# A change to a kernel

A Trainium2 kernel in raw Bass. Each change is traced through the code before it is run; then its result is given, and at the end why.

## The inputs

From the reference program:

~~~python
D_MODEL = 1024
BATCH = 1
SEQ = 256
DEPTH = 1
D_MIX = D_MODEL
ATTN_HEADS = 8
HEAD_DIM = 64
D_ATTN = ATTN_HEADS * HEAD_DIM
CONV_GROUPS = 8
D_CONV = D_MIX - D_ATTN
CONV_WIDTH = 3
IDX_HEADS = 8
IDX_DIM = 64
MAX_TOPK = 256
Q_BLOCK = 128
PEER_HEADS = 8
PEER_KEYS = 128
PEER_EXPERTS = PEER_KEYS * PEER_KEYS
PEER_HALF = 128
PEER_QDIM = 2 * PEER_HALF
PEER_TOPK = 16
EPS = 1e-6
SPLITS = [D_ATTN, D_ATTN, D_ATTN, D_CONV, D_CONV, D_CONV, IDX_HEADS * IDX_DIM, IDX_DIM, IDX_HEADS]
D_IN = sum(SPLITS)
GRID_W = 64
CTX_LEN = 256
RET_HEADS = 4
RET_DK = 256
RET_DV = 512
RET_CHUNK = 128
FOURIER_GROUPS = 4
FOURIER_DG = 256
D_FF = 2816
ROPE_BASE = 10000.0
N_MOD = 9
RET_QK = RET_HEADS * RET_DK
RET_V = RET_HEADS * RET_DV
FOURIER_W = FOURIER_GROUPS * FOURIER_DG
IN_COLS = 2 * RET_QK + 2 * RET_V + FOURIER_W + 2 * D_MODEL
_drawn_inputs = setup_inputs
def setup_inputs(seed=0):
    out = dict(first_inputs(seed))
    for name, value in second_inputs(seed + 1).items():
        if name != "x":
            out[name + "_2"] = value
    return out
def setup_inputs(seed=0):
    import zlib
    import numpy as np
    out = dict(_drawn_inputs(seed))
    spreads = {}
    factors = {'norm2_w': 3.5,
     'q_norm_w': 8.0,
     'k_norm_w': 8.0,
     'conv_b': 8.0,
     'attn_out_norm_w': 3.962,
     'conv_out_norm_w': 4.451,
     'c_ctx_2': 5.199,
     'b_ada_2': 3.814,
     'norm_ffn1_2': 8.0,
     'norm_mix_2': 8.0,
     'decay_bwd_2': 21.36,
     'ret_gn_w_2': 26.01,
     'norm_ffn2_2': 30.93,
     'norm_final_2': 7.905}
    for name, (base, spread) in spreads.items():
        noise = np.random.default_rng([zlib.crc32(name.encode()), seed]).standard_normal(out[name].shape)
        drawn = base * np.exp(spread * noise) if base else spread * noise
        out[name] = __import__('jax').numpy.asarray(drawn.astype(out[name].dtype))
    for name, factor in factors.items():
        out[name] = (out[name] * factor).astype(out[name].dtype)
    return out
~~~

## The kernel

This version passes the check below. Parts that the changes do not touch are left out, as marked.

~~~python
from contextlib import ExitStack
import numpy as np
import concourse.bass as bass
from concourse import mybir
ALU = mybir.AluOpType
ACT = mybir.ActivationFunctionType
F32 = mybir.dt.float32
F32R = mybir.dt.float32r
U32 = mybir.dt.uint32
AX_X = mybir.AxisListType.X
P = 128
D = 1024
KD = D // P
L = 256
NT = L // P
EPS = 1e-6
BANKS = 8
BANK = 512
HEADS, HD = 8, 64
ATT = HEADS * HD
KA = ATT // P
TOPK = L // 4
PH, PK, PSEL = 8, 128, 16
EXPERTS = PK * PK
SLOTS = PH * PSEL
ATT_SCALE = HD ** -0.5
IDX_SCALE = (64 ** -0.5) * (8 ** -0.5)
FILL, TAKEN = -3.0e38, -3.2e38
MASKED = -1.0e30
RH, DK, DV = 4, 256, 512
# ... lines 31 to 34 left out
SLAB = 4096
SPLIT_RING = 3
PIECES = 4
PIECE = SLAB // PIECES
GBUF = 8
# ... lines 40 to 45 stand in the diff
          ("norm_ffn1_2", 8), ("norm_mix_2", 8), ("ret_gn_w_2", 16), ("norm_ffn2_2", 8), ("norm_final_2", 8),
          ("decay", 8)]
EARLY = [("ident", P), ("pair", P), ("causal", NT * L), ("iota16", PSEL), ("age", 2 * NT)]
LATE_DECAY = 2 * NT * L * 2
LATE_DFT = 2 * 2 * 256
# ... lines 51 to 58 left out
PARAM_AT, PARAM_W = offsets(PARAMS)
EARLY_AT, EARLY_W = offsets(EARLY)
def shape_constants():
# ... lines 62 to 66 left out
    early = np.concatenate([np.eye(P, dtype=np.float32), pair, causal.reshape(P, -1), iota16, age.reshape(P, -1)], 1)
# ... lines 68 to 74 left out
    row, col = (tok // 64).astype(np.float32), (tok % 64).astype(np.float32)
    turn = np.concatenate([inv[:, None] * row[None, :], inv[:, None] * col[None, :]], 0).astype(np.float32)
    rope = np.concatenate([np.cos(turn), np.sin(turn)], 1).astype(np.float32)
    xi = np.broadcast_to(np.concatenate([tok + 1, L - tok]).astype(np.float32), (P, 2 * L))
# ... lines 79 to 109 left out
def program(nc, dram, out):
# ... lines 111 to 115 left out
    first_pieces = sum(p[0] < second_at for p in pieces)
    with ExitStack() as ctx:
# ... lines 118 to 123 left out
        def sem(name):
            if name not in sems:
                sems[name] = ctx.enter_context(nc.semaphore(name))
            return sems[name]
        psum = ctx.enter_context(nc.psum_tensor("psum", [P, BANKS, BANK], F32))
        ring, ring_r = twin("ring", RING * SLAB)
        x_t = sb("x_t", KD * L)[:].rearrange("p (k t) -> p k t", k=KD)
        h_words, h_words_r = twin("h_t", KD * L)
        h_t, h_lo = (t[:].rearrange("p (k t) -> p k t", k=KD) for t in (h_words, h_words_r))
        prm = sb("prm", PARAM_W)
        early = sb("early", EARLY_W)
# ... lines 135 to 137 left out
        mod2_v = mod2[:].rearrange("p (m k s) -> p m k s", m=9, s=2)
        cols = sb("cols", 160)
        rstd = sb("rstd", L)
        arena, arena_r = twin("arena", 27648)
        upper_1 = nc.alloc_sbuf_tensor_at("upper_1", [P, PIECES * PIECE], F32R, offset=nc.sbuf_base - 4 * 27648)
        small, small_r = twin("small", 2600)
# ... lines 144 to 146 left out
        place = sb("place", SLOTS, U32)
        def param(name):
            at, w = PARAM_AT[name]
            return prm[:, at:at + w]
# ... lines 151 to 153 left out
        ident = const("ident")
# ... lines 155 to 159 left out
        lg = cols[:, 104:112]
        lg_e, lg_z, lg_z2, lg_s = (cols[:, 112 + 8 * i:120 + 8 * i] for i in range(4))
        fade = cols[:, 144:160]
# ... lines 163 to 166 left out
        F0, G0 = 5120, 11264
# ... lines 168 to 187 left out
        subkeys = arena[:, G0 + 9984:G0 + 12032].rearrange("p (h n) -> p h n", h=2 * PH)
        mod_row = small[0:1, 1536:2560].rearrange("p (a n) -> p a n", a=2)
        y_att = arena[:, F0 + 5120:F0 + 6144].rearrange("p (j t) -> p j t", j=KA)
        pq_t = arena[:, G0:G0 + 4096].rearrange("p (h t) -> p h t", h=2 * PH)
        key_s = arena[:, F0:F0 + 4096].rearrange("p (t h n) -> p t h n", t=NT, h=2 * PH)
        combo = arena[:, F0 + 4096:F0 + 6144].rearrange("p (h n) -> p h n", h=PH)
        pick = h_t
        rows = [arena[:, G0 + i * ROW:G0 + (i + 1) * ROW] for i in range(GBUF)]
        top_v = small[:, 0:256].rearrange("p (h n) -> p h n", h=2 * PH)
        top_i = small[:, 256:512].rearrange("p (h n) -> p h n", h=2 * PH)
        best = small[:, 512:768].rearrange("p (t h n) -> p t h n", t=NT, h=PH)
        half_i = small[:, 768:1024]
        half_id = small[:, 1024:1280]
        id_f = small[:, 1280:1408]
        hsum = small[:, 1408:1424]
        dots = small[:, 1424:1424 + 16].rearrange("p (b n) -> p b n", b=8)
# ... lines 204 to 210 stand in the diff
        rope_tmp = small[:, 2048:2560].rearrange("p (b t) -> p b t", b=2)
# ... lines 212 to 218 stand in the diff
        sq2 = small[:, 0:2048].rearrange("p (k t) -> p k t", k=KD)
        sig = arena[:, 2048:4096].rearrange("p (k t) -> p k t", k=KD)
        rope = arena[:, 4096:4608].rearrange("p (a t) -> p a t", a=2)
        late_xi = arena[:, 4608:5120].rearrange("p (a t) -> p a t", a=2)
# ... lines 223 to 225 left out
        dft_z = arena[:, G0:G0 + 4096].rearrange("p (t g a c) -> p t g a c", t=NT, g=FG, a=2)
        decay_tmp = arena[:, G0 + 5632:G0 + 6656].rearrange("p (a i) -> p a i", a=2)
        dft = arena[:, G0 + 6656:G0 + 7680].rearrange("p (k a c) -> p k a c", k=2, a=2)
        rq_t = arena[:, G0:G0 + 2048].rearrange("p (k t) -> p k t", k=KD)
# ... lines 230 to 238 stand in the diff
        h_lo_2 = arena_r[:, G0 + 6144:G0 + 8192].rearrange("p (k t) -> p k t", k=KD)
        y_mix_lo = arena_r[:, G0 + 5888:G0 + 7936].rearrange("p (k t) -> p k t", k=KD)
        h_hi = small_r[:, 0:2048].rearrange("p (k t) -> p k t", k=KD)
        hid_lo = arena_r[:, F0:F0 + KF * L].rearrange("p (k t) -> p k t", k=KF)
# ... lines 243 to 247 left out
        rg_hi = arena_r[:, G0:G0 + 4096].rearrange("p (a h j t) -> p a h j t", a=2, h=RH, j=2)
# ... lines 249 to 258 left out
        group_done = sem("group_done")
# ... lines 260 to 262 left out
        groups, index, turn = [], {}, {"act": 0, "dve": 0}
# ... lines 264 to 268 left out
        def emptied(name):
            _, who, count = groups[index[name]]
            return drained[who], count
        block = ctx.enter_context(nc.Block())
        @block.tensor
        def _(pe):
            def begin(name, who):
                i = len(groups)
                if i >= BANKS:
                    pe.wait_ge(drained[groups[i - BANKS][1]], groups[i - BANKS][2])
                count = 1 + sum(g[1] == who for g in groups)
                groups.append((name, who, count))
                index[name] = i
                return psum[:, i % BANKS, :]
            def end(ins):
                ins.then_inc(group_done, 1)
# ... lines 285 to 294 left out
            def mm(o, a, b, first, last):
                return nc.tensor.matmul(o, a, b, start=first, stop=last)
# ... lines 297 to 392 left out
            def split_feature(tag, count, hi, lo, who, kb=KD, need=None, start=0):
                need = need or {}
                for n in range(start, start + count):
                    o = begin(f"{tag}{n}", who)
                    for j in range(2):
                        for part in range(kb // KD):
                            (k0, k1, _, _), w_hi, w_lo = next_piece()
                            for k in range(k0, k1):
                                if k in need:
                                    pe.wait_ge(*need.pop(k))
                                last = three(o[:, j * L:(j + 1) * L], w_hi[:, k - k0, :], w_lo[:, k - k0, :],
                                             hi(k), lo[:, k, :], k == 0, k == kb - 1)
                            ends = j == 1 and part == kb // KD - 1
                            piece_end(last, f"{tag}{n}" if ends else None)
# ... lines 407 to 425 left out
            def split_feed_forward(tag, m, f):
                need = norm_need(m)
                for i in range(11):
                    for half, who in ((0, "act"), (1, "dve")):
                        name = f"{tag}_{'ab'[half]}{i}"
                        o = begin(name, who)
                        for j in range(2):
                            _, w_hi, w_lo = next_piece()
                            for k in range(KD):
                                if k in need:
                                    pe.wait_ge(*need.pop(k))
# ... lines 437 to 449 left out
            def squares_by_block(tag, sq=sq2):
                o = begin("ss_" + tag, "dve")
                for k in range(KD):
                    pe.wait_ge(sem("sq_" + tag), k + 1)
# ... lines 454 to 463 stand in the diff
            squares("n1", sq1, KD)
            h1_hi = lambda k: h_hi_1[:, k, :]
            split_feature("iq", 2, h1_hi, h_lo_1, "act", need=norm_need(0))
            pe.wait_ge(sem("h_n1"), 1)
# ... lines 468 to 478 left out
            pe.wait_ge(*emptied("ik"))
# ... lines 480 to 537 left out
            ada_turn(7)
            split_feature("wo", 4, lambda k: h_hi_1[:, k, :], y_mix_lo, "dve",
                          need={k: (sem("y_split"), (k + 2) if k < KA else 1) for k in range(KD)})
            squares_by_block("n2", sq1)
            ada_row(9)
# ... lines 543 to 563 stand in the diff
                    o = begin(f"ht{t}_{i}", "act")
                    for j in range(4):
                        last = nc.tensor.transpose(o[:, j * P:(j + 1) * P], h_t[:, 4 * i + j, t * P:(t + 1) * P], ident)
                    end(last)
            for i in (10, 11):
# ... lines 569 to 578 left out
            for t in range(NT):
                pe.wait_ge(sem("experts"), t + 1)
                for i in range(2):
                    o = begin(f"yt{t}_{i}", "dve")
                    for j in range(4):
# ... lines 584 to 589 stand in the diff
                    for b in range(2):
                        o = begin(f"st{h}_{a}_{b}", "act")
                        for t in range(NT):
# ... lines 593 to 599 stand in the diff
            split_feature("f", 4, h_hi_of, h_lo, "act")
            pe.wait_ge(*emptied("f3"))
            pe.wait_ge(sem("late"), 64)
            for t in range(NT):
# ... lines 604 to 609 left out
            pe.wait_ge(*emptied("z1_3"))
# ... lines 611 to 620 left out
            split_feature("pf", 4, lambda k: mixed_hi[:, k, :], mixed_lo, "dve",
                          need={k: emptied(f"mx{k // 2}") for k in range(0, KD, 2)})
            split_feature("ga", 4, h_hi_of, h_lo, "act")
            split_feature("rq", 4, h_hi_of, h_lo, "dve")
# ... lines 625 to 655 stand in the diff
            split_feature("w2o", 4, lambda k: mixed_hi[:, k, :], m_lo, "dve",
                          need={2 * i: (sem("m_split"), i + 1) for i in range(4)})
            squares_by_block("x3")
            split_feed_forward("f2", 4, 1)
            squares_by_block("fin")
# ... lines 661 to 669 stand in the diff
                    sp.wait_ge(sem("y_mix"), 2 * KA)
                    sp.dma_start(subkeys.rearrange("p h n -> p (h n)"), dram["subkeys"][0]).then_inc(sem("subkeys"), 16)
                if replaced is not None and slabs[replaced][:2] == ("peer_wq", 3):
                    sp.wait_ge(group_done, slab_free[replaced])
                    sp.dma_start(ctx_t.rearrange("p k t -> p (k t)"), dram["ctx"]).then_inc(sem("ctx_landed"), 16)
                if replaced is not None:
# ... lines 676 to 681 stand in the diff
                    for dst, w in ((late_decay, LATE_DECAY), (dft, LATE_DFT), (rope, LATE_ROPE), (late_xi, LATE_XI)):
                        s = "p m t i -> p (m t i)" if w == LATE_DECAY else (
                            "p k a c -> p (k a c)" if w == LATE_DFT else "p a t -> p (a t)")
                        sp.dma_start(dst.rearrange(s), dram["late"][:, at:at + w]).then_inc(sem("late"), 16)
                        at += w
            sp.wait_ge(sem("out_ready"), 1)
            sp.dma_start(out, h_t.rearrange("p k t -> p (k t)")).then_inc(sem("stored"), 16)
            sp.wait_ge(sem("stored"), 16)
        @block.gpsimd
        def _(pool):
            for i in range(first_pieces):
                pool.wait_ge(hi_made, i + 1)
                nc.gpsimd.tensor_tensor(whole(i, ring_r), whole(i, ring), upper(i).bitcast(F32),
                                        ALU.subtract).then_inc(lo_made, 1)
# ... lines 696 to 714 left out
        def _(act):
            taken, roots = [0], [0]
            def root(ap):
                roots[0] += 1
                act.wait_ge(sem("root_in"), roots[0])
                nc.scalar.activation(ap, ap, ACT.Sqrt).then_inc(sem("root_out"), 1)
            hi_count = [0]
            def split_until(q):
                while hi_count[0] <= q:
                    i = hi_count[0]
                    hi_count[0] += 1
                    if i >= PIECES:
                        act.wait_ge(*piece_read[i - PIECES])
                    if i == first_pieces:
                        act.wait_ge(group_done, slab_free[last_in_split])
                    slot, loads, _ = slots[pieces[i][0]]
                    act.wait_ge(landed[slot], 16 * loads)
                    nc.scalar.activation(upper(i), whole(i, ring), ACT.Copy).then_inc(hi_made, 1)
# ... lines 733 to 735 left out
            def take(name):
                _, who, count = groups[index[name]]
                if name in piece_of:
                    ahead(name)
                taken[0] += 1
                assert who == "act" and count == taken[0], (name, who, count, taken[0])
                act.wait_ge(group_done, index[name] + 1)
                return psum[:, index[name] % BANKS, :]
            def drain(ins):
                ins.then_inc(drained["act"], 1)
            def flat(ap):
                return ap.rearrange("p a t -> p (a t)")
            def copy_out(name, dst, func=ACT.Copy, width=BANK, scale=1.0):
                drain(nc.scalar.activation(dst, take(name)[:, 0:width], func, scale=scale))
# ... lines 750 to 762 left out
            def norm_hi(tag, m, shift, names, sq=sq2, hi=h_hi, between=None):
                for k in range(KD):
                    if names:
                        name = names[k * len(names) // KD]
                        ahead(name)
                        act.wait_ge(*emptied(name))
                    nc.scalar.activation(sq[:, k, :], x_t[:, k, :], ACT.Square).then_inc(sem("sq_" + tag), 1)
                root(rstd[:])
                if between:
                    between()
                if m is not None:
                    normed_hi(m, shift, hi)
            def decay_exp(n):
# ... lines 776 to 778 left out
                nc.scalar.activation(decay_tmp[:, a], late_decay[:, a].rearrange("p t i -> p (t i)"), ACT.Exp,
                                     scale=lg[:, 4 * a + h:4 * a + h + 1]).then_inc(sem("decay_exp"), 1)
            def split_ff_act(tag, f):
                for i in range(12):
                    if i < 11:
                        drain(nc.scalar.activation(flat(hid[:, 2 * i:2 * i + 2, :]), take(f"{tag}_a{i}"), ACT.Silu))
# ... lines 785 to 788 left out
                    if i:
                        act.wait_ge(*emptied(f"{tag}_b{i - 1}"))
                        nc.scalar.activation(flat(hid_hi[:, 2 * i - 2:2 * i, :]), flat(hid[:, 2 * i - 2:2 * i, :]),
                                             ACT.Copy).then_inc(sem("hid_hi"), 1)
            def ff_act(tag):
                for i in range(11):
                    drain(nc.scalar.activation(flat(hid[:, 2 * i:2 * i + 2, :]), take(f"{tag}_a{i}"), ACT.Silu))
# ... lines 796 to 804 stand in the diff
            for i in range(4):
                ada_row(i)
                if i:
                    ada_turned(i - 1)
# ... lines 809 to 843 left out
            for t in range(NT):
                for i in range(2 * (t + 1)):
                    dst = p_t0[:, 4 * i:4 * i + 4, :] if t == 0 else p_t1[:, 2 * i:2 * i + 2, :, :]
# ... lines 847 to 851 left out
            for j in range(KA):
                o = take(f"pv{j}")
                nc.scalar.activation(y_att[0:64, j, :], o[0:64, 0:L], ACT.Copy)
                drain(nc.scalar.activation(y_att[64:128, j, :], o[64:128, L:2 * L], ACT.Copy))
# ... lines 856 to 859 left out
            nc.scalar.activation(flat(h_hi_1[:, KA:KD, :]), flat(y_mix[:, KA:KD, :]), ACT.Copy).then_inc(sem("y_hi"), 1)
            ada_row(6)
            root(rstd[:])
            for j in range(KA):
                act.wait_ge(sem("y_mix"), KA + j + 1)
                nc.scalar.activation(h_hi_1[:, j, :], y_mix[:, j, :], ACT.Copy).then_inc(sem("y_hi"), 1)
# ... lines 866 to 868 left out
            ada_row(8)
            ada_turned(7)
            def last_modulation():
                ada_row(9)
# ... lines 873 to 885 stand in the diff
            for i in (10, 11):
# ... lines 887 to 893 stand in the diff
                act.wait_ge(sem("ctx_landed"), 16)
                act.wait_ge(sem("ids"), 2)
                square("ctx1", hid, ctx_t, KD)
                root(rstd[:])
                yield
                yield from ff_act("fc")
                act.wait_ge(*emptied("fc_y7"))
# ... lines 901 to 914 left out
            for t in range(NT):
                act.wait_ge(sem("best"), t + 1)
                flat_best = best[:, t].rearrange("p h n -> p (h n)")
                nc.scalar.activation(flat_best, flat_best, ACT.Exp).then_inc(sem("best_exp"), 1)
# ... lines 919 to 926 left out
            act.wait_ge(sem("lg"), 1)
            for a in range(2):
                for t in range(NT):
                    at = EARLY_AT["age"][0] + 2 * a + t
                    for h in range(RH):
                        c = (a * NT + t) * RH + h
                        last = nc.scalar.activation(fade[:, c:c + 1], early[:, at:at + 1], ACT.Exp,
# ... lines 934 to 945 stand in the diff
            for i in range(4):
                copy_out(f"gf{i}", flat(sig[:, 2 * i:2 * i + 2, :]), ACT.Sigmoid)
            for i in range(4):
                copy_out(f"f{i}", flat(f_t[:, 2 * i:2 * i + 2, :]))
            for t in range(NT):
                for g in range(FG):
                    o = take(f"z{t}_{g}")
                    nc.scalar.activation(dft_z[:, t, g, 0, :], o[:, 0:256], ACT.Copy)
                    drain(nc.scalar.activation(dft_z[:, t, g, 1, :], o[:, 256:512], ACT.Copy, scale=-1.0))
            for i in range(4):
                act.wait_ge(group_done, index[f"mx{i}"] + 1)
                nc.scalar.activation(flat(mixed_hi[:, 2 * i:2 * i + 2, :]), psum[:, index[f"mx{i}"] % BANKS, :],
                                     ACT.Copy).then_inc(sem("mixed_hi"), 1)
            ahead("pf3")
            act.wait_ge(*emptied("pf3"))
            for i in range(4):
                copy_out(f"ga{i}", flat(sig[:, 2 * i:2 * i + 2, :]), ACT.Sigmoid)
            for i in range(8):
                c, t = divmod(i, 2)
# ... lines 965 to 985 stand in the diff
                nc.scalar.activation(flat(mixed_hi[:, 2 * i:2 * i + 2, :]), flat(m_t[:, 2 * i:2 * i + 2, :]),
                                     ACT.Copy).then_inc(sem("m_hi"), 1)
            norm_hi("x3", 4, mod2_v[:, 6, :, 0], [f"w2o{i}" for i in range(4)])
            split_ff_act("f2", 1)
# ... lines 990 to 992 left out
        def _(v):
            taken, steps, roots = [0], {}, [0]
            chain = sem("dve_step")
            def step(ins, s=chain):
                ins.then_inc(s, 1)
                steps[s.name] = steps.get(s.name, 0) + 1
                v.wait_ge(s, steps[s.name])
            lo_count = [first_pieces]
            def split_until(q):
                while lo_count[0] <= q:
                    i = lo_count[0]
                    lo_count[0] += 1
                    v.wait_ge(hi_made, i + 1)
                    nc.vector.tensor_tensor(whole(i, ring_r), whole(i, ring), upper(i).bitcast(F32),
                                            ALU.subtract).then_inc(lo_made, 1)
# ... lines 1008 to 1010 left out
            def take(name):
                _, who, count = groups[index[name]]
                if name in piece_of:
                    ahead(name)
                taken[0] += 1
                assert who == "dve" and count == taken[0], (name, who, count, taken[0])
                v.wait_ge(group_done, index[name] + 1)
                return psum[:, index[name] % BANKS, :]
            def drain(ins):
                step(ins, drained["dve"])
            def flat(ap):
                return ap.rearrange("p a t -> p (a t)")
            TT, TS, STT = nc.vector.tensor_tensor, nc.vector.tensor_scalar, nc.vector.scalar_tensor_tensor
# ... lines 1024 to 1027 left out
            def root(name, dst, width, n):
                drain(TS(dst, take(name)[:, 0:width], 1.0 / n, EPS, ALU.mult, ALU.add))
                rooted(dst)
# ... lines 1031 to 1042 left out
            def split_modulated(tag, m, weight, scale, shift, hi=h_hi, lo=h_lo, late=None):
                if late:
                    root("ss_" + tag, rstd[:], L, D)
                    late()
                step(STT(scale_of[tag], scale, 1.0, weight, ALU.add, ALU.mult))
                if not late:
                    root("ss_" + tag, rstd[:], L, D)
                for k in range(KD + 2):
                    if k < KD:
                        STT(h_t[:, k, :], x_t[:, k, :], scale_of[tag][:, k:k + 1], rstd[:], ALU.mult,
                            ALU.mult).then_inc(sem("h_scaled"), 1)
                    if k >= 2:
                        b = k - 2
                        v.wait_ge(sem("h_hi"), KD * m + b + 1)
                        STT(lo[:, b, :], h_t[:, b, :], shift[:, b:b + 1], hi[:, b, :].bitcast(F32), ALU.add,
                            ALU.subtract).then_inc(sem("h_split"), 1)
                if lo is not h_lo:
                    v.wait_ge(sem("h_split"), KD * (m + 1))
                    for k in range(KD):
                        TS(h_t[:, k, :], h_t[:, k, :], shift[:, k:k + 1], None, ALU.add).then_inc(sem("h_whole"), 1)
                    v.wait_ge(sem("h_whole"), KD * (m + 1))
                    step(nc.vector.memset(stat[:, 0:1], 0.0), sem("h_" + tag))
# ... lines 1065 to 1093 left out
            def residual(names, dst, gate, per):
                n = 0
                for name in names:
# ... lines 1097 to 1102 left out
                    drain(ins)
            def ff_dve(tag, dst, gate):
                for i in range(11):
                    o = take(f"{tag}_b{i}")
                    v.wait_ge(*emptied(f"{tag}_a{i}"))
                    hb = flat(hid[:, 2 * i:2 * i + 2, :])
                    drain(TT(hb, hb, o, ALU.mult))
                    yield
                for i in range(8):
                    drain(STT(dst[:, i, :], take(f"{tag}_y{i}")[:, 0:L], gate[:, i:i + 1], dst[:, i, :],
# ... lines 1113 to 1121 stand in the diff
            step(nc.vector.reciprocal(lg_z, lg_z))
            step(TT(lg_z, lg_z, lg_e, ALU.mult))
            step(TT(lg_z2, lg_z, lg_z, ALU.mult))
            step(TS(lg_s, lg_z2, 1.0 / 17, None, ALU.mult))
# ... lines 1126 to 1129 left out
            step(STT(lg, lg_s, -2.0, lg_e, ALU.mult, ALU.add), sem("lg"))
            v.wait_ge(*emptied("ada3"))
            step(TT(mod1[:, 0:16], mod1[:, 0:16], param("b_ada")[:, 0:16], ALU.add))
            split_modulated("n1", 0, param("norm1_w"), mod1[:, 8:16], mod1[:, 0:8], h_hi_1, h_lo_1)
            v.wait_ge(*emptied("iw"))
            for t in range(NT):
# ... lines 1136 to 1138 left out
                for h in range(8):
                    v.wait_ge(*emptied(f"is{t}_{h}"))
# ... lines 1141 to 1205 left out
            v.wait_ge(*emptied("ada5"))
            step(TT(mod1[:, 16:24], mod1[:, 16:24], param("b_ada")[:, 16:24], ALU.add))
            residual([f"wo{i}" for i in range(4)], x_t, mod1[:, 16:24], 2)
            def late_modulation():
# ... lines 1210 to 1239 stand in the diff
                step(TS(spare, place[:], 4, None, ALU.logical_shift_right))
                step(nc.vector.tensor_copy(hi[:, 0, :], spare))
                step(TS(spare, place[:], 15, None, ALU.bitwise_and))
                step(nc.vector.tensor_copy(hi[:, 1, :], spare))
                hot = pick.rearrange("p k t -> p (k t)").rearrange("p (s n) -> p s n", n=PSEL)
                hot4 = pick.rearrange("p k t -> p (k t)").rearrange("p (h s n) -> p h s n", h=PH, s=PSEL)
                v.wait_ge(*emptied("ht1_1"))
# ... lines 1247 to 1256 left out
                step(TT(bt, bt, hsum[:, 0:8].unsqueeze(2).to_broadcast([P, PH, PSEL]), ALU.subtract), sem("best"))
# ... lines 1258 to 1302 left out
            for t in range(NT):
# ... lines 1304 to 1313 left out
                step(nc.vector.memset(stat[:, 0:1], 0.0), sem("experts"))
            for _ in bg:
                pass
            for t in range(NT):
                for i in range(2):
# ... lines 1319 to 1323 left out
                        if j < 3:
                            step(ins)
                    drain(ins)
            step(nc.vector.memset(stat[:, 0:1], 0.0), sem("experts_added"))
# ... lines 1328 to 1345 stand in the diff
            ahead("f3")
            for i in range(4):
                o = take(f"mx{i}")
                v.wait_ge(sem("mixed_hi"), i + 1)
                drain(TT(flat(mixed_lo[:, 2 * i:2 * i + 2, :]), o, flat(mixed_hi[:, 2 * i:2 * i + 2, :]).bitcast(F32),
                         ALU.subtract))
            v.wait_ge(*emptied("gf3"))
            for i in range(4):
                drain(TT(flat(m_t[:, 2 * i:2 * i + 2, :]), flat(sig[:, 2 * i:2 * i + 2, :]), take(f"pf{i}"), ALU.mult))
            cos = rope[:, 0, :].unsqueeze(1).to_broadcast([P, 2, L])
            sin = rope[:, 1, :].unsqueeze(1).to_broadcast([P, 2, L])
            for tag, dst, scale in (("rq", rq_t, DK ** -0.5), ("rk", rk_t, 1.0)):
                for h in range(RH):
# ... lines 1359 to 1361 left out
                    drain(STT(rope_tmp, o, scale, sin, ALU.mult, ALU.mult))
# ... lines 1363 to 1365 left out
            v.wait_ge(*emptied("rv7"))
            v.wait_ge(*emptied("rg7"))
            def split_gated(h):
                v.wait_ge(sem("rg_hi"), h + 1)
                blocks = slice(4 * h, 4 * h + 4)
# ... lines 1371 to 1391 stand in the diff
                    o = take(f"ot{h}_{t}")
                    for j in range(4):
                        k = 4 * h + j
                        g = rg_t[:, k, t * P:(t + 1) * P]
# ... lines 1396 to 1398 left out
                    drain(ins)
                step(nc.vector.memset(stat[:, 9:10], 0.0), sem("turned"))
            split_gated(RH - 1)
            v.wait_ge(*emptied("ga3"))
            def split_merged(i):
                v.wait_ge(sem("m_hi"), i + 1)
                two = slice(2 * i, 2 * i + 2)
                rest(flat(m_lo[:, two, :]), flat(m_t[:, two, :]), flat(mixed_hi[:, two, :]), "m_split")
            for i in range(4):
                s = flat(sig[:, 2 * i:2 * i + 2, :])
                m = flat(m_t[:, 2 * i:2 * i + 2, :])
                drain(TT(s, s, take(f"pr{i}"), ALU.mult))
# ... lines 1411 to 1436 left out
def kernel(**inputs):
# ... lines 1438 to 1440 left out
    early, late = shape_constants()
# ... lines 1442 to 1453 left out
    params = np.concatenate([parts[n] if n in parts else _columns(a[n]) for n, _ in PARAMS], 1)
# ... lines 1455 to 1472 left out
    feeds, dram = {}, {}
    for name, array in arrays.items():
        feeds["in_" + name] = np.ascontiguousarray(array)
        dram[name] = nc.dram_tensor("in_" + name, array.shape, F32, kind="ExternalInput").ap()
# ... lines 1477 to 1480 left out
~~~

## The check

Each version is built for the chip and then run in the instruction-level simulator with its race detector on. The run must end, and the outputs must be finite and agree with the reference within bounds. A version can fail by a data race, a semaphore race, a deadlock, NaN or inf, wrong values, a read of memory that it has not written, or a refusal by the build. The simulator fills memory that was never written with NaN and refuses most reads of bytes that still belong to an earlier tile.

## Change 1, to the kernel above

~~~diff
--- before.py
+++ after.py
@@ -40,6 +40,7 @@
 ROW = 2 * D
 EARLY_MOD = 2
 BATCH = 2
+CHOICE_STEPS = 4 * (PH // 2) + 3
 ROUND = 16
 PARAMS = [("c", 8), ("c2", 16), ("b_ada", 48), ("b_ada_2", 72), ("norm1_w", 8), ("norm2_w", 8), ("q_norm_w", 1),
           ("k_norm_w", 1), ("conv_w", 12), ("conv_b", 4), ("attn_out_norm_w", 4), ("conv_out_norm_w", 4),
@@ -204,7 +205,7 @@
         acts = small[:, 1440:1456].rearrange("p (b n) -> p b n", b=8)
         weights = small[:, 1456:1472].rearrange("p (b n) -> p b n", b=8)
         max8 = small[:, 1472:1480]
-        stat = small[:, 1480:1496]
+        stat = small[:, 2568:2584]
         mxs = small[:, 1496:1504]
         iw = small[:, 1504:1520].rearrange("p (t h) -> p t h", t=NT)
         xi = small[:, 1536:2048].rearrange("p (a t) -> p a t", a=2)
@@ -212,7 +213,7 @@
         hid = arena[:, F0:F0 + KF * L].rearrange("p (k t) -> p k t", k=KF)
         kc = arena[:, F0:F0 + 2048].rearrange("p (t n) -> p t n", t=NT)
         vc = arena[:, F0 + 2048:F0 + 6144].rearrange("p (t n) -> p t n", t=NT)
-        k_fade = [h_t[:, 2 * i:2 * i + 2, :] for i in range(4)]
+        k_fade = [arena[:, G0 + 2048 + i * 512:G0 + 2560 + i * 512].rearrange("p (t n) -> p t n", t=NT) for i in range(4)]
         state = arena[:, G0 + 8192:G0 + 16384].rearrange("p (h a b v) -> p h a b v", h=RH, a=2, b=2)
         late_decay = arena[:, 2048:4096].rearrange("p (m t i) -> p m t i", m=4, t=NT)
         decay_t = arena[:, 0:2048].rearrange("p (h t i) -> p h t i", h=RH, t=NT)
@@ -230,9 +231,11 @@
         rk_t = arena[:, G0 + 2048:G0 + 4096].rearrange("p (k t) -> p k t", k=KD)
         rv = arena[:, F0:F0 + 4096].rearrange("p (t n) -> p t n", t=NT)
         rg_t = arena[:, G0 + 4096:G0 + 8192].rearrange("p (k t) -> p k t", k=16)
-        q_faded = h_t[:, 0:4, :].rearrange("p (a k) t -> p a k t", a=2)
-        sc_t = h_t[:, 4:6, :]
-        o_n = h_t[:, 6:8, :].rearrange("p a t -> p (a t)")
+        pair_of = lambda ap: ap.rearrange("p (a k t) -> p a k t", a=2, k=2)
+        q_faded = [pair_of(h_words[:, 0:1024]), pair_of(small[:, 512:1536])]
+        sc_t = [h_words[:, 1024:1536].rearrange("p (s t) -> p s t", s=NT),
+                small[:, 2048:2560].rearrange("p (s t) -> p s t", s=NT)]
+        o_n = [h_words[:, 1536:2048], small[:, 0:512]]
         h_hi_1 = arena_r[:, F0:F0 + 2048].rearrange("p (k t) -> p k t", k=KD)
         h_lo_1 = arena_r[:, F0 + 2048:F0 + 4096].rearrange("p (k t) -> p k t", k=KD)
         h_hi_2 = arena_r[:, G0 + 4096:G0 + 6144].rearrange("p (k t) -> p k t", k=KD)
@@ -454,10 +457,11 @@
                     last = mm(o[:, 0:L], ones[:], sq[:, k, :], k == 0, k == KD - 1)
                 end(last)
             pe.wait_ge(sem("ones"), 1)
-            pe.wait_ge(sem("params"), 48)
             pe.wait_ge(sem("silu_c"), 2)
             for i in range(4):
                 ada_row(i)
+                if i == 1:
+                    pe.wait_ge(sem("early_landed"), 16)
                 if i:
                     ada_turn(i - 1)
             ada_turn(3)
@@ -543,21 +547,18 @@
             ada_turn(8)
             ada_turn(9)
             need = norm_need(1)
-            for i in range(5):
-                if i < 4:
-                    split_feature("pq", 2, lambda k: h_hi_2[:, k, :], h_lo_2, "act", need=need, start=2 * i)
-                    need = None
-                if i == 1:
+            for i in range(4):
+                split_feature("pq", 2, lambda k: h_hi_2[:, k, :], h_lo_2, "act", need=need, start=2 * i)
+                need = None
+                if i == 0:
                     pe.wait_ge(sem("subkeys"), 16)
-                if i:
-                    pe.wait_ge(*emptied(f"pq{2 * i - 1}"))
-                    for t in range(NT):
-                        o = begin(f"ks{t}_{i - 1}", "act")
-                        for j in range(4):
-                            hp = 4 * (i - 1) + j
-                            last = mm(o[:, j * P:(j + 1) * P], pq_t[:, hp, t * P:(t + 1) * P], subkeys[:, hp, :],
-                                      True, True)
-                        end(last)
+                pe.wait_ge(*emptied(f"pq{2 * i + 1}"))
+                for t in range(NT):
+                    o = begin(f"ks{t}_{i}", "act")
+                    for j in range(4):
+                        hp = 4 * i + j
+                        last = mm(o[:, j * P:(j + 1) * P], pq_t[:, hp, t * P:(t + 1) * P], subkeys[:, hp, :], True, True)
+                    end(last)
             pe.wait_ge(sem("h_n2"), 1)
             for t in range(NT):
                 for i in range(2):
@@ -584,6 +585,7 @@
                         last = nc.tensor.transpose(o[:, j * P:(j + 1) * P],
                                                    y_of[t][:, (4 * i + j) * P:(4 * i + j + 1) * P], ident)
                     end(last)
+            squares_by_block("x1")
             for h in range(RH):
                 for a in range(2):
                     pe.wait_ge(sem("k_fade"), 2 * h + a + 1)
@@ -593,7 +595,6 @@
                             last = mm(o[:, 0:DV], k_fade[(2 * h + a) % 4][:, t, b * P:(b + 1) * P],
                                       vc[:, t, h * DV:(h + 1) * DV], t == 0, t == 1)
                         end(last)
-            squares_by_block("x1")
             split_feed_forward("f1", 2, 0)
             squares_by_block("x2")
             split_feature("gf", 4, h_hi_of, h_lo, "act", need=norm_need(3))
@@ -625,31 +626,35 @@
             split_feature("rk", 4, h_hi_of, h_lo, "dve")
             split_token("rv", 4, h_hi, h_lo)
             split_feature("rg", 8, h_hi_of, h_lo, "act")
-            for h in range(RH):
-                pe.wait_ge(sem("q_faded"), h + 1)
+            def scores(h):
                 o = begin(f"sc{h}", "dve")
                 for t in range(NT):
                     for b in range(2):
                         last = mm(o[:, t * L:(t + 1) * L], rk_t[:, 2 * h + b, t * P:(t + 1) * P], rq_t[:, 2 * h + b, :],
                                   b == 0, b == 1)
                 end(last)
+            scores(0)
+            for h in range(RH):
+                pe.wait_ge(sem("q_faded"), h + 1)
                 for t in range(NT):
                     o = begin(f"o{h}_{t}", "dve")
                     n = 0
                     for a in range(2):
                         for b in range(2):
-                            mm(o[:, 0:DV], q_faded[:, a, b, t * P:(t + 1) * P], state[:, h, a, b, :], n == 0, False)
+                            mm(o[:, 0:DV], q_faded[h % 2][:, a, b, t * P:(t + 1) * P], state[:, h, a, b, :], n == 0, False)
                             n += 1
                     pe.wait_ge(*emptied(f"sc{h}"))
                     for s in range(NT):
-                        last = mm(o[:, 0:DV], sc_t[:, s, t * P:(t + 1) * P], rv[:, s, h * DV:(h + 1) * DV],
+                        last = mm(o[:, 0:DV], sc_t[h % 2][:, s, t * P:(t + 1) * P], rv[:, s, h * DV:(h + 1) * DV],
                                   False, s == 1)
                     end(last)
+                if h + 1 < RH:
+                    scores(h + 1)
                 for t in range(NT):
                     pe.wait_ge(*emptied(f"o{h}_{t}"))
                     o = begin(f"ot{h}_{t}", "dve")
                     for j in range(4):
-                        last = nc.tensor.transpose(o[:, j * P:(j + 1) * P], o_n[:, j * P:(j + 1) * P], ident)
+                        last = nc.tensor.transpose(o[:, j * P:(j + 1) * P], o_n[t][:, j * P:(j + 1) * P], ident)
                     end(last)
             split_feature("pr", 4, lambda k: rg_hi[:, k % 4 // 2, k // 4, k % 2, :], rg_lo, "dve", kb=16,
                           need={4 * h: (sem("rg_split"), h + 1) for h in range(RH)})
@@ -661,9 +666,7 @@
             assert used[0] == len(slabs)
         @block.sync
         def _(sp):
-            for src, dst in (("params", prm), ("early", early), ("x", x_t)):
-                d = dst[:] if src != "x" else x_t.rearrange("p k t -> p (k t)")
-                sp.dma_start(d, dram[src]).then_inc(sem("params"), 16)
+            sp.dma_start(prm[:], dram["params"]).then_inc(sem("params"), 16)
             for n, (name, i, words) in enumerate(slabs):
                 slot, _, replaced = slots[n]
                 if slabs[n][:2] == ("peer_wq", 1):
@@ -676,6 +679,9 @@
                     sp.wait_ge(group_done, slab_free[replaced])
                 at = slot * SLAB
                 sp.dma_start(ring[:, at:at + words], dram[name][i]).then_inc(landed[slot], 16)
+                if n == 1:
+                    sp.dma_start(x_t.rearrange("p k t -> p (k t)"), dram["x"]).then_inc(sem("x_landed"), 16)
+                    sp.dma_start(early[:], dram["early"]).then_inc(sem("early_landed"), 16)
                 if n == second_at + SPLIT_RING - 1:
                     sp.wait_ge(sem("experts_added"), 1)
                     at = 0
@@ -796,9 +802,10 @@
                     yield
                 for i in range(8):
                     yield
-            act.wait_ge(sem("params"), 48)
+            act.wait_ge(sem("params"), 16)
             nc.scalar.activation(silu_c, param("c"), ACT.Silu).then_inc(sem("silu_c"), 1)
             nc.scalar.activation(silu_c2, param("c2"), ACT.Silu).then_inc(sem("silu_c"), 1)
+            act.wait_ge(sem("x_landed"), 16)
             square("n1", sq1, x_t, KD)
             act.wait_ge(sem("lg_abs"), 1)
             nc.scalar.activation(lg_e, lg_z, ACT.Exp, scale=-1.0).then_inc(sem("lg_exp"), 1)
@@ -873,13 +880,11 @@
                 ada_turned(8)
                 ada_turned(9)
             norm_hi("n2", 1, mod1[:, 24:32], [f"wo{i}" for i in range(4)], sq1, h_hi_2, last_modulation)
-            for i in range(5):
-                if i < 4:
-                    for n in (2 * i, 2 * i + 1):
-                        copy_out(f"pq{n}", flat(pq_t[:, 2 * n:2 * n + 2, :]))
-                if i:
-                    for t in range(NT):
-                        copy_out(f"ks{t}_{i - 1}", key_s[:, t, 4 * i - 4:4 * i, :].rearrange("p h n -> p (h n)"))
+            for i in range(4):
+                for n in (2 * i, 2 * i + 1):
+                    copy_out(f"pq{n}", flat(pq_t[:, 2 * n:2 * n + 2, :]))
+                for t in range(NT):
+                    copy_out(f"ks{t}_{i}", key_s[:, t, 4 * i:4 * i + 4, :].rearrange("p h n -> p (h n)"))
             for t in range(NT):
                 for i in range(2):
                     copy_out(f"ht{t}_{i}", h2[:, t, i * BANK:(i + 1) * BANK])
@@ -887,7 +892,7 @@
                 ada_row(i)
                 ada_turned(i)
             def background():
-                for i in range(EARLY_MOD, 28 + EARLY_MOD):
+                for i in range(EARLY_MOD, CHOICE_STEPS + EARLY_MOD):
                     if i < 18:
                         copy_out(f"ada2_{i}", mod2[:, 8 * i:8 * i + 8], width=8)
                     yield
@@ -934,12 +939,13 @@
                                                     scale=lg[:, 4 * a + h:4 * a + h + 1])
             last.then_inc(sem("fade"), 1)
             act.wait_ge(sem("experts_added"), 1)
+            norm_hi("x1", 2, mod2_v[:, 0, :, 0], None)
             for h in range(RH):
                 for a in range(2):
                     for b in range(2):
                         copy_out(f"st{h}_{a}_{b}", state[:, h, a, b, :])
-            split_until(first_pieces + PIECES - 1)
-            norm_hi("x1", 2, mod2_v[:, 0, :, 0], None)
+                    if h == RH - 1:
+                        split_until(first_pieces + PIECES // 2 * (a + 1) - 1)
             act.wait_ge(sem("late"), 64)
             split_ff_act("f1", 0)
             norm_hi("x2", 3, mod2_v[:, 3, :, 0], [f"f1_y{i}" for i in range(8)])
@@ -965,21 +971,24 @@
                 copy_out(f"rv{i}", rv[:, t, c * BANK:(c + 1) * BANK])
             for i in range(8):
                 copy_out(f"rg{i}", flat(rg_t[:, 2 * i:2 * i + 2, :]), ACT.Silu)
-            for h in range(RH + 1):
+            def xi_of(h):
                 if h:
                     act.wait_ge(sem("q_faded"), h)
-                if h < RH:
-                    for a in range(2):
-                        last = nc.scalar.activation(xi[:, a, :], late_xi[:, a, :], ACT.Exp,
-                                                    scale=lg[:, 4 * a + h:4 * a + h + 1])
-                    last.then_inc(sem("xi"), 1)
-                if h:
-                    for t in range(NT):
-                        root(stat[:, 8:9])
-                    act.wait_ge(sem("turned"), h)
-                    nc.scalar.activation(rg_hi[:, :, h - 1].rearrange("p a j t -> p a (j t)"),
-                                         rg_t[:, 4 * h - 4:4 * h, :].rearrange("p (a j) t -> p a (j t)", a=2),
-                                         ACT.Copy).then_inc(sem("rg_hi"), 1)
+                for a in range(2):
+                    last = nc.scalar.activation(xi[:, a, :], late_xi[:, a, :], ACT.Exp,
+                                                scale=lg[:, 4 * a + h:4 * a + h + 1])
+                last.then_inc(sem("xi"), 1)
+            xi_of(0)
+            xi_of(1)
+            for h in range(RH):
+                if h + 2 < RH:
+                    xi_of(h + 2)
+                for t in range(NT):
+                    root(stat[:, 8:9])
+                act.wait_ge(sem("turned"), h + 1)
+                nc.scalar.activation(rg_hi[:, :, h].rearrange("p a j t -> p a (j t)"),
+                                     rg_t[:, 4 * h:4 * h + 4, :].rearrange("p (a j) t -> p a (j t)", a=2),
+                                     ACT.Copy).then_inc(sem("rg_hi"), 1)
             for i in range(4):
                 ahead(f"pr{i}")
                 act.wait_ge(sem("merged"), i + 1)
@@ -1113,9 +1122,11 @@
                               ALU.mult, ALU.add))
                     yield
             step(nc.vector.memset(ones[:], 1.0), sem("ones"))
-            v.wait_ge(sem("params"), 48)
+            v.wait_ge(sem("params"), 16)
             step(STT(lg_z, param("decay"), -1.0, param("decay"), ALU.mult, ALU.max), sem("lg_abs"))
             step(nc.vector.memset(padded[:, :, 0:2], 0.0))
+            v.wait_ge(sem("early_landed"), 16)
+            v.wait_ge(sem("x_landed"), 16)
             step(TS(flat(fill), const("causal"), 1.0, -FILL, ALU.subtract, ALU.mult))
             v.wait_ge(sem("lg_exp"), 1)
             step(TS(lg_z, lg_e, 2.0, None, ALU.add))
@@ -1210,30 +1221,39 @@
                 v.wait_ge(*emptied("ada9"))
                 step(TT(mod1[:, 24:40], mod1[:, 24:40], param("b_ada")[:, 24:40], ALU.add), sem("mod1_ready"))
             split_modulated("n2", 1, param("norm2_w"), mod1[:, 32:40], mod1[:, 24:32], h_hi_2, h_lo_2, late_modulation)
-            def top16(values, out_v, out_i):
-                step(nc.vector.max(out_v[:, 0:8], values))
-                step(nc.vector.max_index(out_i[:, 0:8], out_v[:, 0:8], values))
-                step(nc.vector.match_replace(values, out_v[:, 0:8], values, FILL))
-                step(nc.vector.max(out_v[:, 8:16], values))
-                step(nc.vector.max_index(out_i[:, 8:16], out_v[:, 8:16], values))
+            def top16(rows_of):
+                stages = (lambda a, o, i: nc.vector.max(o[:, 0:8], a),
+                          lambda a, o, i: nc.vector.max_index(i[:, 0:8], o[:, 0:8], a),
+                          lambda a, o, i: nc.vector.match_replace(a, o[:, 0:8], a, FILL),
+                          lambda a, o, i: nc.vector.max(o[:, 8:16], a),
+                          lambda a, o, i: nc.vector.max_index(i[:, 8:16], o[:, 8:16], a))
+                mark = {}
+                for n, stage in enumerate(stages):
+                    for r, row in enumerate(rows_of):
+                        if n:
+                            v.wait_ge(chain, mark[r])
+                        stage(*row).then_inc(chain, 1)
+                        steps[chain.name] = mark[r] = steps.get(chain.name, 0) + 1
+                v.wait_ge(chain, steps[chain.name])
             def choose_experts(t):
                 fv = found[:].rearrange("p (h n) -> p h n", h=2 * PH)
-                for hp in range(2 * PH):
-                    v.wait_ge(*emptied(f"ks{t}_{hp // 4}"))
-                    top16(key_s[:, t, hp, :], top_v[:, hp, :], fv[:, hp, :])
+                pl = place[:].rearrange("p (h n) -> p h n", h=PH)
+                tv = top_v.rearrange("p (h a) n -> p h a n", a=2)
+                ti = top_i.rearrange("p (h a) n -> p h a n", a=2)
+                wide, two = [P, PH, PSEL, PSEL], [P, 2, PSEL, PSEL]
+                for g in range(PH // 2):
+                    v.wait_ge(*emptied(f"ks{t}_{g}"))
+                    for hp in (4 * g, 4 * g + 2):
+                        top16([(key_s[:, t, n, :], top_v[:, n, :], fv[:, n, :]) for n in (hp, hp + 1)])
+                        yield
+                    hs = slice(2 * g, 2 * g + 2)
+                    step(TT(combo[:, hs].rearrange("p h (i j) -> p h i j", i=PSEL),
+                            tv[:, hs, 0, :].unsqueeze(3).to_broadcast(two), tv[:, hs, 1, :].unsqueeze(2).to_broadcast(two),
+                            ALU.add))
+                    yield
+                    top16([(combo[:, h, :], best[:, t, h, :], pl[:, h, :]) for h in (2 * g, 2 * g + 1)])
                     yield
                 step(nc.vector.tensor_copy(flat(top_i), found[:]))
-                tv = top_v.rearrange("p (h a) n -> p h a n", a=2)
-                ti = top_i.rearrange("p (h a) n -> p h a n", a=2)
-                wide = [P, PH, PSEL, PSEL]
-                step(TT(combo.rearrange("p h (i j) -> p h i j", i=PSEL),
-                        tv[:, :, 0, :].unsqueeze(3).to_broadcast(wide), tv[:, :, 1, :].unsqueeze(2).to_broadcast(wide),
-                        ALU.add))
-                yield
-                pl = place[:].rearrange("p (h n) -> p h n", h=PH)
-                for h in range(PH):
-                    top16(combo[:, h, :], best[:, t, h, :], pl[:, h, :])
-                    yield
                 hi = half_i.rearrange("p (a n) -> p a n", a=2)
                 hid_ = half_id.rearrange("p (a n) -> p a n", a=2)
                 spare = found[:, 0:SLOTS]
@@ -1328,18 +1348,20 @@
             v.wait_ge(*emptied("kc3"))
             v.wait_ge(*emptied("vc7"))
             v.wait_ge(sem("fade"), 1)
-            for h in range(RH):
-                for a in range(2):
-                    n = 2 * h + a
-                    if n >= 4:
-                        v.wait_ge(*emptied(f"st{(n - 4) // 2}_{(n - 4) % 2}_1"))
-                    for t in range(NT):
-                        c = (a * NT + t) * RH + h
-                        step(TS(k_fade[n % 4][:, t, :], kc[:, t, h * DK:(h + 1) * DK], fade[:, c:c + 1], None, ALU.mult),
-                             sem("k_fade") if t == NT - 1 else chain)
-            v.wait_ge(*emptied(f"st{RH - 1}_1_1"))
+            def fade_keys(n):
+                h, a = divmod(n, 2)
+                if n >= 4:
+                    v.wait_ge(*emptied(f"st{(n - 4) // 2}_{(n - 4) % 2}_1"))
+                for t in range(NT):
+                    c = (a * NT + t) * RH + h
+                    step(TS(k_fade[n % 4][:, t, :], kc[:, t, h * DK:(h + 1) * DK], fade[:, c:c + 1], None, ALU.mult),
+                         sem("k_fade") if t == NT - 1 else chain)
+            for n in range(4):
+                fade_keys(n)
+            split_modulated("x1", 2, param("norm_ffn1_2"), mod2_v[:, 1, :, 0], mod2_v[:, 0, :, 0])
+            for n in range(4, 2 * RH):
+                fade_keys(n)
             split_until(first_pieces + PIECES - 1)
-            split_modulated("x1", 2, param("norm_ffn1_2"), mod2_v[:, 1, :, 0], mod2_v[:, 0, :, 0])
             v.wait_ge(sem("late"), 64)
             split_ff_dve("f1", 0, half_gate["x1"])
             split_modulated("x2", 3, param("norm_mix_2"), mod2_v[:, 4, :, 0], mod2_v[:, 3, :, 0])
@@ -1371,21 +1393,27 @@
                 rest(rg_lo[:, blocks, :].rearrange("p (a j) t -> p a (j t)", a=2),
                      rg_t[:, blocks, :].rearrange("p (a j) t -> p a (j t)", a=2),
                      rg_hi[:, :, h].rearrange("p a j t -> p a (j t)"), "rg_split")
-            for h in range(RH):
+            def fade_queries(h):
                 v.wait_ge(sem("xi"), h + 1)
                 for a in range(2):
-                    step(TT(q_faded[:, a], rq_t[:, 2 * h:2 * h + 2, :], xi[:, a, :].unsqueeze(1).to_broadcast([P, 2, L]),
-                            ALU.mult), sem("q_faded") if a else chain)
-                drain(TT(flat(sc_t), take(f"sc{h}"), flat(decay_t[:, h]), ALU.mult))
+                    step(TT(q_faded[h % 2][:, a], rq_t[:, 2 * h:2 * h + 2, :],
+                            xi[:, a, :].unsqueeze(1).to_broadcast([P, 2, L]), ALU.mult), sem("q_faded") if a else chain)
+            def decay_scores(h):
+                drain(TT(flat(sc_t[h % 2]), take(f"sc{h}"), flat(decay_t[:, h]), ALU.mult))
+            fade_queries(0)
+            decay_scores(0)
+            for h in range(RH):
+                if h + 1 < RH:
+                    fade_queries(h + 1)
                 for t in range(NT):
                     o = take(f"o{h}_{t}")
                     step(nc.vector.bn_stats(stat[:, 0:6], o))
                     step(nc.vector.bn_aggr(stat[:, 6:8], stat[:, 0:6]))
                     step(TS(stat[:, 8:9], stat[:, 7:8], EPS, None, ALU.add))
                     rooted(stat[:, 8:9])
-                    if t:
-                        v.wait_ge(group_done, index[f"ot{h}_0"] + 1)
-                    drain(TS(o_n, o, stat[:, 6:7], stat[:, 8:9], ALU.subtract, ALU.mult))
+                    drain(TS(o_n[t], o, stat[:, 6:7], stat[:, 8:9], ALU.subtract, ALU.mult))
+                if h + 1 < RH:
+                    decay_scores(h + 1)
                 if h:
                     split_gated(h - 1)
                 for t in range(NT):
~~~

### Trace

1. Hunks in order.
- `CHOICE_STEPS` = 4*4+3 = 19 is defined.
- `stat` moves from `small[1480:1496]` to `small[2568:2584]`.
- `k_fade` moves from `h_t` to arena G0+2048..G0+4096.
- `q_faded`, `sc_t`, `o_n` become pairs over `h_words` and `small`.
- PE start: the `params` 48 wait goes, and `early_landed` is awaited at i == 1.
- PE `pq`/`ks` loop is reordered, with `subkeys` awaited at i == 0.
- PE `squares_by_block("x1")` goes before the `st` groups.
- PE retention: `scores(0)` is hoisted, and `scores(h+1)` goes before `ot{h}`.
- SP: params first, then x and early after slab 1.
- ACT: new waits, `pq`/`ks` order, background length, `norm_hi("x1")` before the `st` copies, split `xi_of`.
- DVE: start waits, paired `top16`, per-group choice, `fade_keys` around x1, pipelined retention.

2. Choice length. Old yields before the omitted tail: 16+1+8 = 25, plus 3 gives 28. New: four per g, 16, plus 3 gives 19, the constant. `range(2, 21)` still covers `ada2_2`..`ada2_17`. The three tail yields are in omitted lines; the old constant agrees with them.

3. `stat`. `small` is 2600 wide, so 2584 fits. `mod_row` and `rope_tmp` end at 2560, `h_hi` and `sq2` at 2048. No printed view touches 2568..2584. The old place would lie inside `q_faded[1]` (512..1536), so the move is needed.

4. `k_fade`. Each buffer is 512 words, viewed [P,2,256]; four fill G0+2048..4096. `rows[1]` held those bytes, and DVE reaches `fade_keys` only after finishing the experts and `yt`. `kc`/`vc` occupy 5120..11264, below G0. `state` starts at G0+8192, `dft` at G0+6656, `decay_tmp` at G0+5632. All disjoint. `dft_z` and `rk_t` share the bytes, but are written after groups that follow every `st` on PE, and matmuls complete in program order.

5. Startup. SP issues params, slabs 0 and 1, then x and early. Who reads each? ACT waits `params` 16 for `silu_c`, then `x_landed` before `square("n1")`. DVE waits both before `const("causal")`. PE reads `ident` first in `ada_turn(0)`, after the wait at i == 1. ACT reads `age` without its own wait, but after `sem("lg")`, which DVE raises after waiting for `early_landed`; that orders it. The body of `ada_row` is omitted. Does an ACT/DVE cycle arise? DVE raises `lg_abs` before its x wait, and ACT needs it after its squares; x depends on neither. No cycle.

6. `pq`/`ks`. PE: pq0, pq1, ks0_0, ks1_0, pq2... ACT takes the same order, so its assert counts hold. Could PE wait for `subkeys` before SP can issue them? They are issued at slab `peer_wq` 1, before that slab's own free wait. pq0 and pq1 use eight-block pieces, two each, thus slab 0 only. SP gets past slab 0 without needing `ks`. ks0_0 waits for pq1's copy, so `pq_t` blocks 0..3 are written. No hang.

7. `top16`. Suppose chain = c. Stage 0 gives marks c+1, c+2; stage 1 row 0 waits c+1 and becomes c+3; row 1 waits c+2 and becomes c+4. The last marks are c+9, c+10, and the end waits c+10. Can a wait for c+1 be met by row 1's increment? The Trainium skill's PSUM page gives the VectorE queue as strict FIFO, and row 1 is issued second on one datapath; the wait remains tied to the earlier result. Rows are disjoint, and all start in quadrant 0.

8. Choice data. For g the wait is `ks{t}_{g}`, covering hp 4g..4g+3, the pairs (4g,4g+1),(4g+2,4g+3). `hs` = 2g..2g+1 reads exactly those `top_v` rows. Broadcast shape [P,2,16,16] matches `combo[:, hs]`. `found` is copied to `top_i` before `spare` reuses it. `combo` (F0+4096..6144) is now written when only ks0_0 is out; `key_s` ends at F0+4096, `pq_t` starts at F0+6144. An old tenant, `y_att`, finished before `wo`. `place` and `best` were already written while the other t was processed.

9. x1 region. ACT: x1 squares, root, hi, then `st`. DVE: `fade_keys` 0..3 without waits on `st`, then x1, then 4..7. PE: ss_x1, then `st`. Does bank reuse close a loop? The eighth `st` group waits for ss_x1's drain, which DVE does during x1 without any `st`. `fade_keys(4)` waits `st0_0_1`, which needs only k_fade 1 and ACT after x1. `fade_keys(7)` waits `st1_1_1`. All proceed. `h_t` is overwritten by x1, but `k_fade` no longer lives there. `hid` in f1 overwrites `vc` after the f1 group completes, behind all `st` matmuls. ACT splits two pieces at h=3,a=0 and two at a=1; DVE subtracts afterwards. The location of `upper` in that phase is omitted; its tenancy begins only after `slab_free[last_in_split]`, and no `st` needs a slab.

10. `scores(0)` lost its `q_faded` wait. Who orders rope's writes of `rq_t`/`rk_t`? Order of groups: rk0..3 (dve), rv0..7, rg0..7, sc0. `begin("rv7")` is eight after rk3, so PE waits for rk3's drain. Head 0 of rk was finished before: the rope additions (omitted lines) read `rope_tmp`, which the next head overwrites, and the drain of rk3 comes three heads later. rk3's final additions come after its drain, but `scores(0)` reads blocks 0 and 1 only. `scores(1)` follows `q_faded` 1, issued after all rope work and the waits for rv7 and rg7. Closed as far as those lines stepped their writes.

11. Retention takes. PE: sc0,o0_0,o0_1,sc1,ot0_0,ot0_1,o1_0,o1_1,sc2,... DVE: sc0, o0_0,o0_1, sc1, ot0_0.. and so on; last head has no sc. Same order. sc2 is eight after sc0, already drained.

12. xi. `xi_of(1)` waits q_faded 1; DVE `fade_queries(1)` waits xi 2. Iteration 0: `xi_of(2)` waits q_faded 2, raised before DVE's first root. Iteration 2 does not reach 4. Then roots, turned, `rg_hi`. DVE iteration 1 needs xi 3, issued before ACT's roots of 0. `split_gated(0)` waits rg_hi 1, which follows turned 1. No cycle.

13. Buffer reuse. `fade_queries(2)` writes `q_faded[0]` after DVE took o0_1; `sc_t[0]` for head 2 is written in iteration 1 after o0_1. `o_n[0]` in iteration 1 follows the take of ot0_0, so the removed `ot{h}_0` wait is covered by two buffers. `small[0:1536]` was `h_hi`, whose PE reads ended before rg7 drained. `q_faded[1]` ends at 1536 where `xi` starts; `sc_t[1]` equals `rope_tmp`, finished on DVE. ACT's `rg_hi(h)` overwrites `rq_t`/`rk_t` of head h only; `scores(h+1)` reads the next head.

14. Weighing: no fault is found. The riskiest access is `scores(0)` reading `rk_t` without `q_faded`; `begin`'s drain wait at rv7 orders it. What remains uncertain is in omitted lines (rope steps, background phase, `small` beyond 2560). The forecast is a pass.

Verdict before the run: it passes the check (chance of passing: 82 in 100).

### Result

The version passed the check.

## Why change 1 passed

A near version failed with a data race:

~~~text
RaceCondition: Single-core race (core 0)
WRITE(small) without proper synchronization with prior op READ(small) which is PE instruction #6202, but this WRITE is only synchronized with PE instructions through #6192.
Prior Instruction I-6914 :  PE Matmult out=[dt.float32@psum_set+2560:[[4096, 128], [1, 512]]] in=[dt.float32@arena_set+23040:[[27648, 128], [1, 512]], dt.float32@small_set+1408:[[2600, 128], [1, 128]]] start_tensor_calc=False stop_tensor_calc=False tile_size=(128, 128) tile_position=(0, 0) 
Current Instruction I-15445 : DVE Memset wait:S[dve_drained]>=90 out=[dt.float32@small_set+1489:[[2600, 128], [1, 1]]] mode=Const constant=0  update:S[turned]++1
~~~

From that version to this one:

~~~diff
--- before.py
+++ after.py
@@ -206,5 +206,5 @@
         weights = small[:, 1456:1472].rearrange("p (b n) -> p b n", b=8)
         max8 = small[:, 1472:1480]
-        stat = small[:, 1480:1496]
+        stat = small[:, 2568:2584]
         mxs = small[:, 1496:1504]
         iw = small[:, 1504:1520].rearrange("p (t h) -> p t h", t=NT)
~~~

`q_faded` is now a pair, and its second buffer is `small[:, 512:1536]`. In iteration 0 the Vector engine runs `fade_queries(1)` into it. It then writes statistics to `stat[:, 0:9]` and raises `turned` with `nc.vector.memset(stat[:, 9:10], 0.0)`. With `stat = small[:, 2568:2584]` these words lie outside every printed view of `small`, and 2584 is within its 2600 words.

The near version kept `stat` at `small[:, 1480:1496]`, inside that buffer. Its memset hit word 1480 + 9 = 1489. The matmul named reads 128 words from 1408, which are 512 + 3·256 + 128, so a = b = t = 1. Its `state` operand at 23040 is 21504 + 1536, head 1. The blamed pair is therefore an `o1_1` matmul and, likely, head 0's memset. That memset follows the take of `ot0_1`, and PE issues `o1_0` and `o1_1` with no wait on it. The rule comes from the message: a write needs synchronisation with the prior read. No wait could mend the values anyway, since head 0's statistics (1480 to 1488) would overwrite faded queries before head 1 reads them (values not run). In the kernel before the change `q_faded` stood in `h_t`, so `stat` at 1480 was clear of it.

The trace in hindsight. The forecast was right. Step 3 decided it: the old place "would lie inside `q_faded[1]` (512..1536), so the move is needed", which is exactly the overlap the near run reports. It did not name the racing pair, and step 14 called `scores(0)` the riskiest access, which no message bears on. Steps 2, 4, 9 and 10 leaned partly on left-out lines: the tail yields, the end of the expert phase, the place of `upper`, and the rope additions. The pass settles the doubts about yields, `upper`, the `scores(0)` hoist and `small` beyond 2560 for the simulator only; the chip was not run.

To carry over. When a buffer is doubled into a shared scratch tensor, intersect its word range with every small view already there, including statistics and words written only to raise a semaphore, and check what is written while the new buffer is live.
